# A change to a kernel

A Trainium2 kernel in Tile. Each change is traced through the code before it is run; then its result is given, and at the end why.

## The inputs

From the reference program:

~~~python
D_MODEL = 1024
BATCH = 1
SEQ = 512
DEPTH = 2
CHUNK = 64
HEAD_DIM = 64
N_MIX_HEADS = D_MODEL // HEAD_DIM
MEM_HEADS = 4
SELF_HEADS = N_MIX_HEADS - MEM_HEADS
SWA_KV_HEADS = 3
SWA_GROUP = SELF_HEADS // SWA_KV_HEADS
WINDOW = 128
WINDOW_CHUNKS = WINDOW // CHUNK
ROT_DIM = HEAD_DIM // 4
ROT_HALF = ROT_DIM // 2
ROPE_THETA = 500000.0
FOX_BLOCK = 128
MEM_LEN = 256
D_FF = ((8 * D_MODEL // 3 + 127) // 128) * 128
N_EXPERTS = 8
TOP_K = 2
EXPERT_BLOCK = 128
LN_EPS = 1e-5
NEG = -1e30
ATTN_SCALE = HEAD_DIM ** -0.5
DN_ALPHA = (2.0 * DEPTH) ** 0.25
DN_BETA = (8.0 * DEPTH) ** -0.25
N_SWA_LAYERS = (DEPTH + 1) // 2
N_FOX_LAYERS = DEPTH // 2
SWA_IN = (SELF_HEADS + 2 * SWA_KV_HEADS + MEM_HEADS) * HEAD_DIM
FOX_IN = (3 * SELF_HEADS + MEM_HEADS) * HEAD_DIM + SELF_HEADS
kernel_name = "hybrid_swa_fox_memxattn_deepnorm_moe"
_drawn_inputs = setup_inputs
def setup_inputs(seed: int = 0) -> dict:
    key = jax.random.key(seed)
    ks = jax.random.split(key, 20)
    nrm = jax.random.normal
    f32 = jnp.float32
    x = nrm(ks[0], (BATCH, SEQ, D_MODEL), f32)
    mem = nrm(ks[1], (BATCH, MEM_LEN, D_MODEL), f32)
    offset = jax.random.randint(ks[2], (BATCH, 1), 0, 1 << 16, dtype=jnp.int32)
    positions = offset + jnp.arange(SEQ, dtype=jnp.int32)[None, :]
    sd = D_MODEL ** -0.5
    sf = D_FF ** -0.5
    return {
        "x": x,
        "mem": mem,
        "positions": positions,
        "w_in_swa": nrm(ks[3], (N_SWA_LAYERS, D_MODEL, SWA_IN), f32) * sd,
        "attn_sinks": nrm(ks[4], (N_SWA_LAYERS, SELF_HEADS), f32) * 0.5,
        "w_in_fox": nrm(ks[5], (N_FOX_LAYERS, D_MODEL, FOX_IN), f32) * sd,
        "b_forget": jax.random.uniform(ks[6], (N_FOX_LAYERS, SELF_HEADS), f32, 1.0, 4.0),
        "w_mem_kv": nrm(ks[7], (DEPTH, D_MODEL, 2 * MEM_HEADS * HEAD_DIM), f32) * sd,
        "w_out": nrm(ks[8], (DEPTH, D_MODEL, D_MODEL), f32) * sd * DN_BETA,
        "ln_attn_g": 1.0 + 0.02 * nrm(ks[9], (DEPTH, D_MODEL), f32),
        "ln_attn_b": 0.02 * nrm(ks[10], (DEPTH, D_MODEL), f32),
        "w_ffn_in": nrm(ks[11], (N_SWA_LAYERS, D_MODEL, 2 * D_FF), f32) * sd,
        "w_ffn_out": nrm(ks[12], (N_SWA_LAYERS, D_FF, D_MODEL), f32) * sf * DN_BETA,
        "w_router": nrm(ks[13], (N_FOX_LAYERS, D_MODEL, N_EXPERTS), f32) * sd,
        "b_router": 0.01 * nrm(ks[14], (N_FOX_LAYERS, N_EXPERTS), f32),
        "w_exp_in": nrm(ks[15], (N_FOX_LAYERS, N_EXPERTS, D_MODEL, 2 * D_FF), f32) * sd,
        "w_exp_out": nrm(ks[16], (N_FOX_LAYERS, N_EXPERTS, D_FF, D_MODEL), f32) * sf * DN_BETA,
        "ln_ffn_g": 1.0 + 0.02 * nrm(ks[17], (DEPTH, D_MODEL), f32),
        "ln_ffn_b": 0.02 * nrm(ks[18], (DEPTH, D_MODEL), f32),
    }
def setup_inputs(seed=0):
    import zlib
    import numpy as np
    out = dict(_drawn_inputs(seed))
    spreads = {}
    factors = {'attn_sinks': 39.954, 'b_router': 3.446}
    for name, (base, spread) in spreads.items():
        noise = np.random.default_rng([zlib.crc32(name.encode()), seed]).standard_normal(out[name].shape)
        drawn = base * np.exp(spread * noise) if base else spread * noise
        out[name] = __import__('jax').numpy.asarray(drawn.astype(out[name].dtype))
    for name, factor in factors.items():
        out[name] = (out[name] * factor).astype(out[name].dtype)
    return out
~~~

## The kernel

This version passes the check below. Parts that the changes do not touch are left out, as marked.

~~~python
import math
from contextlib import ExitStack
import concourse.bass as bass
import concourse.tile as tile
from concourse import mybir
from concourse._compat import with_exitstack
FT = mybir.dt.float32
BF = mybir.dt.bfloat16
FH = mybir.dt.float16
I32 = mybir.dt.int32
AF = mybir.ActivationFunctionType
OP = mybir.AluOpType
AX = mybir.AxisListType
PSUM = bass.MemoryType.PSUM
D = 1024
S = 512
NT = S // 128
KD = D // 128
FF = 2816
KF = FF // 128
HD = 64
NH = 12
MH = 4
ML = 256
NEXP = 8
ALPHA = 4.0 ** 0.25
EPS = 1e-5
NEG = -1e30
INV_FREQ = [1.0, 0.1939227432012558, 0.03760603070259094, 0.007292664609849453,
            0.0014142135623842478, 0.00027424818836152554, 5.3182957344688475e-05, 1.0313385246263351e-05]
TWO_PI = 2.0 * math.pi
C1 = 6.28125
C2 = 1015.0 / 524288.0
C3 = TWO_PI - C1 - C2
PI_F = 3.1415925
MAGIC = 12582912.0
SW = 256.0
SX = 4.0
SM = 16.0
SA = 16.0
SQ = 8.0
SV = 8.0
SP = 4096.0
SG = 32768.0
DS = 1.0 / (SX * SW)
CS = HD ** -0.5 / (SQ * SQ)
CHUNK = 2096
PIECE = 1048
CAP = [156, 128, 148, 130, 140, 136, 168, 128]
TURN = [0, 6, 2, 5, 3, 4, 1, 7]
NDEEP = 4
LAST = NEXP - 1
CMAX = max(CAP)
FAR = 4096.0
NRAW = 3
PN = 2
KEEP = 1
PRE = 4
LDV = 2
NQK = 3
ORDS, ORDX = "WFSOTMLN", "wFSTMNLO"
SWAF = "k0+20 k1+21 k2+22 k3+23 00 10 01 11 02 12 - 03 13 - o o o o o"
FOXC = "vv vv q k hh h h - hh h h - hh h h - h h h h h h h h - - o o o oo -"
# ... lines 64 to 69 stand in the diff
GROUPS = ((0, 1024), (1024, 1024), (2048, 768))
class Weights:
    only = 0
    def __init__(self, nc, raw, hl):
        self.nc, self.raw, self.hl = nc, raw, hl
        self.first, self.chunks = [0], []
        self.dma, self.cut, self.hcut, self.hpos = 0, 0, 0, 0
        self.wait = []
        self.done = 0
        self.deep, self.more = None, 0
        self.from_ = 1 << 30
        self.piece = PIECE
        self.shut = True
    def widen(self, pool, n):
        self.deep, self.more = pool, n
    def add(self, *parts):
        for src, n in parts:
            assert n <= CHUNK
            self.chunks.append([src, n, None, None])
        self.first.append(len(self.chunks))
        return len(self.first) - 2
    def load(self):
        while self.dma < len(self.chunks):
            i = self.dma - self.from_
            if i >= 0 and self.shut:
                return
            pool, back = self.raw, NRAW
            if i >= NRAW:
                if self.deep is None:
                    return
                ring = NRAW + self.more
                pool = self.raw if i % ring < NRAW else self.deep
                back = ring
            if self.dma >= self.cut + back:
                return
            c = self.chunks[self.dma]
            t = c[2] = pool.tile([128, CHUNK], FT, name="raw", bufs=NRAW if pool is self.raw else self.more)
            src = c[0]() if callable(c[0]) else c[0]
            self.nc.sync.dma_start(split_like(t[:, :c[1]], src), src)
            self.dma += 1
            if self.only == self.dma:
                return
    def load_n(self, n):
        self.only = self.dma + n
        self.load()
        self.only = 0
    def upper(self, force):
        if self.hcut >= len(self.chunks):
            return False
        c = self.chunks[self.hcut]
        if c[3] is None:
            if self.hcut - NHL >= self.done:
                assert not force
                return False
            c[3] = [self.hl.tile([128, CHUNK], FH, name=n) for n in ("wh", "wl")]
        if c[2] is None:
            self.load()
            if c[2] is None:
                assert not force
                return False
        t, (h, l) = c[2], c[3]
        p, e = self.hpos, min(self.hpos + self.piece, c[1])
        self.nc.scalar.activation(h[:, p:e], t[:, p:e], AF.Copy, scale=SW)
        self.wait.append((t[:, p:e], h[:, p:e], l[:, p:e], e == c[1]))
        self.hpos = e
        if e == c[1]:
            self.hcut, self.hpos = self.hcut + 1, 0
        return True
    def lower(self):
        src, h, l, end = self.wait.pop(0)
        self.nc.vector.scalar_tensor_tensor(l, src, SW, h, op0=OP.mult, op1=OP.subtract)
        if end:
            self.cut += 1
            self.load()
    def tick(self, n=1, force=False):
        for _ in range(n):
            new = self.upper(force)
            if self.wait and (len(self.wait) > LAG or not new):
                self.lower()
    def need(self, i):
# ... lines 150 to 182 left out
def trunk_kernel(ctx, tc, x, mem, positions, w_in_swa, attn_sinks, w_in_fox, b_forget, w_mem_kv, w_out,
# ... lines 184 to 187 left out
    rawp = ctx.enter_context(tc.tile_pool(name="rawp", bufs=NRAW))
# ... lines 189 to 193 left out
    ps = ctx.enter_context(tc.tile_pool(name="ps", bufs=1, space=PSUM))
    ctx.enter_context(tc.manual_schedule())
    def bank(name="A"):
        return ps.tile([128, 512], FT, name="bk", tag="A", bufs=4)
    def bank2():
        return ps.tile([128, 2, 512], FT, name="bk2", tag="S", bufs=2)
# ... lines 200 to 321 left out
        R["before"] = base.tile([128, 128], BF, name="before")
        nc.vector.tensor_scalar(R["before"], jp, 0.0, None, op0=OP.is_gt)
# ... lines 324 to 334 left out
    def transposed(src, dst, t, before=lambda q: None):
# ... lines 336 to 453 left out
    def att_trans(it):
# ... lines 455 to 459 left out
        for j0 in range(0, nh * nkb, 4):
            n = min(4, nh * nkb - j0)
            b = bank().rearrange("p (k n) -> p k n", n=128)
            for j in range(n):
                hh, kb = divmod(j0 + j, nkb)
                nc.tensor.transpose(b[:, j, :], it["P"][:, hh, kb * 128:(kb + 1) * 128], identf)
            o = (slice(None), slice(j0, j0 + n))
# ... lines 467 to 486 left out
    class Att:
# ... lines 488 to 491 left out
        def step(self, it=None, fill=()):
# ... lines 493 to 506 left out
            if b:
                todo["T"] = lambda: lows.extend(att_trans(b))
# ... lines 509 to 1007 left out
    crow, room, full, spare, turn, first, before, ones, wr, br = [
        R[n] for n in ("crow", "room", "full", "spare", "turn", "first", "before", "ones", "wr", "br")]
# ... lines 1010 to 1047 left out
    def turn1(t):
        pT[t] = op.tile([128, 2, KD, 128], FH, name="P", bufs=3)
        transposed(xtok[:, t, :], (pT[t][:, 0], pT[t][:, 1]), 0, lambda q: pair(t, q))
# ... lines 1051 to 1070 left out
                                 start=i == 0, stop=i == t)
        c = slice(t0, t1)
        cross(posm[:, c], posm[:, c],
              pb[:, 32 + t0 * NEXP:32 + t1 * NEXP].rearrange("p (t e) -> p t e", e=NEXP), OP.add)
    def first_list(t0, t1):
        n = t1 - t0
        own = small.tile([128, NT, NEXP], FT, name="own")[:, :n]
        cross(own, posm[:, t0:t1], oh0[:, None, :].to_broadcast([128, n, NEXP]), OP.mult)
        nc.vector.tensor_reduce(pos0[:, t0:t1], own, axis=AX.X, op=OP.add)
        for t in range(t0, t1):
            nc.vector.tensor_scalar(oh_[0][:, t, :CAP[0]], iota_c[:, :CAP[0]], pos0[:, t:t + 1], None, op0=OP.is_equal)
    C0 = CAP[0]
    CM = min(C0, 128)
    xe_out = []
    def choose(js, ts):
        for j in js:
            i, k = divmod(j, KD)
            for t in ts:
                v = rows_of(i, t)[:, k // 4, k % 4 * 128:k % 4 * 128 + 128]
                o = xe_out[i][:, k // 4, k % 4 * CM:k % 4 * CM + CM]
                nc.tensor.matmul(o, v, oh_[0][:, t, :CM], start=k % 4 == 0 and t == 0, stop=t == NT - 1,
                                 skip_group_check=True)
                if C0 > CM:
                    o = xe_out[2][:, j * (C0 - CM):(j + 1) * (C0 - CM)]
                    nc.tensor.matmul(o, v, oh_[0][:, t, CM:C0], start=j == 0 and t == 0, stop=t == NT - 1,
                                     skip_group_check=True)
    def chosen_to(XA, i, parts, f):
        for q in parts:
            if q < 2:
                o, v = XA[i][:, 4 * q:4 * q + 4, :CM], xe_out[i][:, q, :4 * CM]
            elif C0 > CM:
                n = KD * (C0 - CM)
                o, v = XA[i][:, :, CM:C0], xe_out[2][:, i * n:i * n + n]
            else:
                continue
            f(o, v.rearrange("p (k c) -> p k c", k=o.shape[1]))
    oh_ = []
    def aside(t, h, k):
        if (t, h, k) == (2, 0, 3):
            route(0)
        if (t, h, k) == (3, 0, 3):
            route(1)
            ranks(0, 2, *rank_tmp())
        if (t, h, k) == (3, 0, 5):
            turn1(2)
        if (t, h, k) == (3, 1, 3):
            route(2)
            ranks(2, 3, *rank_tmp())
        if (t, h, k) == (3, 1, 11):
            oh_.append(op.tile([128, NT, CMAX], FH, name="PTh", bufs=2))
            pb3 = bank()
            choice(pb3)
            places_of(0, 3, pb3)
        if (t, h, k) == (3, 1, 15):
            xe_out.extend([bank2(), bank2(), bank()])
    def fox_all():
        yield from mem_items(Qm, KM1, VM1, op, 6)
        for p in range(4):
            yield from fox_items(p)
        for pair in zip(fox_items(4), fox_items(5)):
            yield from pair
        yield from (None,) * 3
    def fox_fills(n):
        for ch in n:
            if ch == "v":
                yield v_fill(vs.pop(0))
            if ch == "h":
                p, h, w = order.pop(0)
                yield qk_fill(p, w, 256 * h, 256 * h + 256)
            if ch in "qk":
                for h in range(2):
                    order.remove((0, h, int(ch == "k")))
                yield qk_fill(0, int(ch == "k"))
            if ch == "o":
                yield lambda: out_half(u_o1, mixT, gb1, *out_left.pop(0), turn1, aside)
    out_left = [(t, h) for t in range(NT) for h in range(2)]
    gb1 = ln_load(op, ln_attn_g[1], ln_attn_b[1])
    order = [(p, h, w) for p in range(4) for h in range(2) for w in (1, 0)]
    order += [(p, h, w) for h in range(2) for p in (4, 5) for w in (1, 0)]
    for it, n in zip(fox_all(), FOXC.split(), strict=True):
# ... lines 1151 to 1164 stand in the diff
    for i in range(NT):
        nc.tensor.matmul(pb[:, 64:64 + NEXP], ones, selb[:, i, :], start=i == 0, stop=i == NT - 1)
    choose(range(2 * KD), [NT - 1])
    fo.close()
    mix1.close()
    cx.close()
    deepx, dp = phase("rawd")
    W.widen(dp, NDEEP)
    W.load_n(PRE)
    mex, me = phase("moe")
    def small_t(name, shape, dt=FT):
        return me.tile(shape, dt, name=name)
    g4 = small_t("g4", V4)
    posS = small_t("posS", V3)
    XE = {}
    def blocks(s):
        return [(r, min(128, CAP[s] - r)) for r in range(0, CAP[s], 128)]
    def places(pool, col, c):
        oh = pool.tile([128, NT, CMAX], FH, name="oh", bufs=2)
        for t in range(NT):
            nc.vector.tensor_scalar(oh[:, t, :c], iota_c[:, :c], col(t), None, op0=OP.is_equal)
        return oh
    def fetch(pool, oh, n, rows_too=True):
        b = bank()
        idx = pool.tile([128, 2], I32, name="idx", bufs=2)
        to = pool.tile([128, 2], I32, name="to", bufs=2)
        rows = []
        for r, m in n:
            i = r // 128
            for t in range(NT):
                nc.tensor.matmul(b[:m, 2 * i:2 * i + 2], oh[:, t, r:r + m], tid[:, t, :], start=t == 0,
                                 stop=t == NT - 1)
        for r, m in n:
            i = r // 128
            if not rows_too:
                break
            nc.vector.tensor_copy(idx[:m, i:i + 1], b[:m, 2 * i:2 * i + 1])
            g = pool.tile([128, D], FT, name=f"xg{i}")
            nc.gpsimd.indirect_dma_start(out=g[:m, :], out_offset=None, in_=x2d,
                                         in_offset=bass.IndirectOffsetOnAxis(ap=idx[:m, i:i + 1], axis=0))
            rows.append(g)
        sums_at(pool, b, n, to)
        return rows, b, idx, to
    def sums_at(pool, b, n, to):
        w = pool.tile([128, 2], FT, name="tow", bufs=2)
        for r, m in n:
            i = r // 128
            nc.vector.scalar_tensor_tensor(w[:m, i:i + 1], b[:m, 2 * i + 1:2 * i + 2], 1.0, spare[:m, i:i + 1],
                                           op0=OP.subtract, op1=OP.mult)
            nc.vector.tensor_add(to[:m, i:i + 1], w[:m, i:i + 1], b[:m, 2 * i:2 * i + 1])
    def add_rows(y, to, i, m):
        nc.gpsimd.indirect_dma_start(out=total, out_offset=bass.IndirectOffsetOnAxis(ap=to[:m, i:i + 1], axis=0),
                                     in_=y[:m, :], in_offset=None, compute_op=OP.add)
    def flip(rows, n, xe):
        for (r, m), g in zip(n, rows):
            for q in range(2):
                b = bank().rearrange("p (k n) -> p k n", n=128)
                for k in range(4):
                    nc.tensor.transpose(b[:, k, :m], g[:m, (4 * q + k) * 128:(4 * q + k + 1) * 128],
                                        identf[:m, :m])
                o = (slice(None), slice(4 * q, 4 * q + 4), slice(r, r + m))
                high(xe[0][o], b[:, :, :m], SX)
                low(xe[1][o], b[:, :, :m], SX, xe[0][o])
    def gate_pair(pool, C, w, xe, act, i, tick, nj=2):
        wh, wl = w
        b = bank2()
        for jj in range(nj):
            f = slice(jj * 128, jj * 128 + 128)
            for s in range(2):
                for k in range(KD):
                    mm3(b[:, jj, s * C:s * C + C], wh[:, s, k, f], wl[:, s, k, f], xe[0][:, k, :C], xe[1][:, k, :C],
                        k == 0, k == KD - 1)
                tick()
        b = b[:, :nj]
        sa = pool.tile([128, 4, CMAX], FT, name="sa", bufs=nj)[:, :nj]
        j = slice(nj * i, nj * i + nj)
        def first():
            nc.scalar.activation(sa[:, :, :C], b[:, :, :C], AF.Silu, scale=DS)
        def second():
            nc.vector.scalar_tensor_tensor(sa[:, :, :C], b[:, :, C:2 * C], DS * SA, sa[:, :, :C], op0=OP.mult,
                                           op1=OP.mult)
        def third():
            high(act[0][:, j, :C], sa[:, :, :C])
        def fourth():
            low(act[1][:, j, :C], sa[:, :, :C], 1.0, act[0][:, j, :C])
        return first, second, third, fourth
    def down_group(C, w, act, acc, k0, kn, tick):
        wh, wl = w
        for d in range(4):
            f = slice(d * 128, d * 128 + 128)
            o = acc[d // 2][:, (d % 2) * C:(d % 2) * C + C]
            for k in range(kn):
                kk = k0 + k
                first = kk == 0 and d % 2 == 0
                lastk = kk == KF - 1
                nc.tensor.matmul(o, wh[:, k, f], act[0][:, kk, :C], start=first, stop=False, skip_group_check=True)
                nc.tensor.matmul(o, wh[:, k, f], act[1][:, kk, :C], start=False, stop=False, skip_group_check=True)
                nc.tensor.matmul(o, wl[:, k, f], act[0][:, kk, :C], start=False, stop=lastk, skip_group_check=True)
            tick()
    def blocks_of(C, u, n, c0, nb, xe, b, tick, passes=(0, 1, 2)):
        for kk in range(0, KD, 2):
            a = W.first[u] + kk // 2
            wh = W.need_high(a) if 2 not in passes else W.need(a)[0]
            wl = None if 2 not in passes else W.need(a)[1]
            for f in range(nb):
                o = b[:, f // 2, (f % 2) * C:(f % 2) * C + C]
                for k in (kk, kk + 1):
                    c = (k - kk) * n + c0 + f * 128
                    for p in passes:
                        w = (wl if p == 2 else wh)[:, c:c + 128]
                        nc.tensor.matmul(o, w, xe[p == 1][:, k, :C], start=p == 0 and k == 0 and f % 2 == 0,
                                         stop=p == 2 and k == KD - 1, skip_group_check=True)
            if nb == 4 or kk % 4:
                tick()
            if c0 + nb * 128 == n and 2 in passes:
                W.free(u, kk // 2 + 1)
    def quad(C, b, up, sa, act, j0, nb):
        v = b[:, :nb // 2, :2 * C].rearrange("p a (f c) -> p a f c", c=C)
        sv = sa[:, :nb, :C].rearrange("p (a f) c -> p a f c", f=2)
        j = slice(j0, j0 + nb)
        if not up:
            return [lambda: nc.scalar.activation(sv, v, AF.Silu, scale=DS)]
        return [lambda: nc.vector.scalar_tensor_tensor(sv, v, DS * SA, sv, op0=OP.mult, op1=OP.mult),
                lambda: high(act[0][:, j, :C], sa[:, :nb, :C]),
                lambda: nc.gpsimd.tensor_sub(act[1][:, j, :C], sa[:, :nb, :C], act[0][:, j, :C])]
    def down_wide(C, u, act, acc, k0, kn, tick):
        wh, wl = unit(u, D)
        for j in range(0, kn, 2):
            for d in range(KD):
                c = slice(d * 128, d * 128 + 128)
                o = acc[d // 2][:, (d % 2) * C:(d % 2) * C + C]
                for k in (j, j + 1):
                    kk = k0 + k
                    first = kk == 0 and d % 2 == 0
                    nc.tensor.matmul(o, wh[:, k, c], act[0][:, kk, :C], start=first, stop=False, skip_group_check=True)
                    nc.tensor.matmul(o, wh[:, k, c], act[1][:, kk, :C], start=False, stop=False, skip_group_check=True)
                    nc.tensor.matmul(o, wl[:, k, c], act[0][:, kk, :C], start=False, stop=kk == KF - 1,
                                     skip_group_check=True)
                if d % 4 == 3:
                    tick()
            if j + 2 < kn:
                W.free(u, j // 2 + 1)
    def rows_out(s, C, acc, g, to):
        yt = mx.tile([128, KD, CMAX], FT, name="yt")
        def lift(q):
            nc.scalar.activation(yt[:, 2 * q:2 * q + 2, :C], acc[q][:, :2 * C].rearrange("p (d c) -> p d c", c=C),
                                 AF.Copy, scale=1.0 / (SA * SW * SG))
        def turn_back(r, m, h, yr):
            i, c = r // 128, slice(512 * h, 512 * h + 512)
            b = bank()
            for d in range(4):
                nc.tensor.transpose(b[:m, d * 128:(d + 1) * 128], yt[:, 4 * h + d, r:r + m], identf)
            nc.scalar.activation(yr[:m, c], b[:m, :], AF.Identity, scale=g[:m, i:i + 1])
            if s == LAST - 1:
# ... lines 1319 to 1325 stand in the diff
        return steps
    def join(x, m, c, b, g, st):
        nc.vector.scalar_tensor_tensor(x[:m, c], b[:m, :], g, x[:m, c], op0=OP.mult, op1=OP.add)
        nc.vector.bn_stats(st, x[:m, c])
    def down_direct(C, w, act, acc, k0, kn, tick, cols=((0, 512),), between=None):
        wh, wl = w
        for c0, c1 in cols:
            o, c = (acc[0][:C, c0:c1] if len(acc) == 1 else acc[c0 // 256][:C, :256]), slice(c0, c1)
            for k in range(kn):
                kk = k0 + k
                a, b = act[0][:, kk, :C], act[1][:, kk, :C]
                nc.tensor.matmul(o, a, wh[:, k, c], start=kk == 0, stop=False, skip_group_check=True)
                nc.tensor.matmul(o, a, wl[:, k, c], start=False, stop=False, skip_group_check=True)
                nc.tensor.matmul(o, b, wh[:, k, c], start=False, stop=kk == KF - 1, skip_group_check=True)
                if k % 2:
                    tick()
            if between:
                between(c0, c1)
    def down_rows(pool, C, n, acc, put):
        yt = pool.tile([128, 4, CMAX], FT, name="yt")
        for q in range(2):
            nc.scalar.activation(yt[:, 2 * q:2 * q + 2, :C],
                                 acc[q][:, :2 * C].rearrange("p (d c) -> p d c", c=C), AF.Copy, scale=1.0 / (SA * SW))
        def later():
            for r, m in n:
                b = bank()
                for d in range(4):
                    nc.tensor.transpose(b[:m, d * 128:(d + 1) * 128], yt[:, d, r:r + m], identf)
                put(r, m, b)
        return later
    V2 = [128, NEXP, NEXP]
    a2, b2, c2 = small_t("a2", V2), small_t("b2", V2), small_t("c2", V2)
    cnt, key, slot, cntS, nits, cum8 = [small_t(n, [128, NEXP]) for n in ("cnt", "key", "slot", "cntS", "nits", "cum8")]
    ose = small_t("ose", V2)
    more = small_t("more", [128, NEXP, NT])
    toti = small_t("toti", [128, 1], I32)
    def look(o, m, v, tmp):
        cross(tmp, m, v[:, None, :].to_broadcast(V2), OP.mult)
        nc.vector.tensor_reduce(o, tmp, axis=AX.X, op=OP.add)
    top = small_t("top", [128, NEXP])
    over = small_t("over", [128, NEXP, NT])
    tot = small_t("tot", [128, 1])
    def beyond():
        nc.vector.max(out=top, in_=key)
        cross(over, top[:, :, None].to_broadcast([128, NEXP, NT]), full, OP.is_gt)
        nc.vector.tensor_reduce(tot, over.rearrange("p a b -> p (a b)"), axis=AX.X, op=OP.add)
        nc.vector.tensor_copy(toti, tot)
    def order_of():
        nc.vector.scalar_tensor_tensor(key, oh0, FAR * NEXP, first, op0=OP.mult, op1=OP.add)
        nc.vector.scalar_tensor_tensor(key, pb[:, 64:64 + NEXP], float(NEXP), key, op0=OP.mult, op1=OP.add)
        nc.vector.tensor_copy(cnt, pb[:, 64:64 + NEXP])
        cross(a2, key[:, None, :].to_broadcast(V2), key[:, :, None].to_broadcast(V2), OP.is_gt)
        nc.vector.tensor_reduce(slot, a2, axis=AX.X, op=OP.add)
        cross(ose, slot[:, None, :].to_broadcast(V2), turn[:, :, None].to_broadcast(V2), OP.is_equal)
        look(cntS, ose, cnt, b2)
        cross(more, cntS[:, :, None].to_broadcast([128, NEXP, NT]), room, OP.is_gt)
    def lower(o, v):
        nc.vector.tensor_scalar(o, v, SX, None, op0=OP.mult)
    XE[0] = XA
    chosen_to(XA, 0, range(3), lambda o, v: high(o, v, SX))
    chosen_to(XA, 1, range(2), lower)
    chosen_to(XA, 1, range(2, 3), lambda o, v: high(o, v, SX))
    xTx.close()
    eidf = small_t("eidf", [128, NEXP])
    eid = small_t("eid", [128, NEXP], I32)
    sel = [small_t("sel1", V3), small_t("sel2", V3)]
    t3 = small_t("t3", V3)
    pr = small_t("pr", [128, 8, NT])
    gt = small_t("gt", [128, 6, NT])
    gateE = small_t("gateE", V3)
    gateS = small_t("gateS", V3)
    parts = small_t("parts", [128, NT, NEXP, 3], FH)
    def chosen(o, i, v):
        cross(t3, sel[i], v, OP.mult)
        nc.vector.tensor_reduce(o, t3, axis=AX.X, op=OP.add)
    def lists():
        look(eidf, ose, iota8, a2)
        nc.vector.tensor_copy(eid, eidf)
        cross(g4, ose[:, None, :, :].to_broadcast(V4), posm[:, :, None, :].to_broadcast(V4), OP.mult)
        nc.vector.tensor_reduce(posS, g4, axis=AX.X, op=OP.add)
# ... lines 1406 to 1449 left out
    pend, calm = [], []
    def late_work():
        while pend:
            pend.pop(0)()
    def tick():
        if pend:
            pend.pop(0)()
        if calm:
            next(chores, None)
        W.tick(1 if W.hcut >= W.done + LEAD else 2)
    X = {}
    st6 = small_t("st6", [128, 2, 12])
    st7 = small_t("st7", [128, 24])
    def own_gates(s, oh, b):
        g = me.tile([128, 2], FT, name="gown", bufs=2)
        for r, m in blocks(s):
            i = r // 128
            o = b[:m, 8 + 3 * i:11 + 3 * i]
            for t in range(NT):
                nc.tensor.matmul(o, oh[:, t, r:r + m], parts[:, t, s, :], start=t == 0, stop=t == NT - 1)
        for r, m in blocks(s):
            i = r // 128
            o = b[:m, 8 + 3 * i:11 + 3 * i]
            nc.vector.tensor_reduce(g[:m, i:i + 1], o, axis=AX.X, op=OP.add)
        return g
    def residual(s, rows):
        X[s] = [me.tile([128, D], FT, name="x6"), rows[1]] if len(rows) > 1 else [rows[0]]
        for (r, m), x, o in zip(blocks(s), X[s], rows):
            nc.scalar.activation(x[:m, :], o[:m, :], AF.Copy, scale=ALPHA)
    def sums_of(s, idx):
        for i, (r, m) in enumerate(blocks(s)):
            nc.gpsimd.indirect_dma_start(out=X[s][i][:m, :], out_offset=None, in_=total,
                                         in_offset=bass.IndirectOffsetOnAxis(ap=idx[:m, i:i + 1], axis=0),
                                         compute_op=OP.add)
    def rows_done(s, i, st, to):
        m = blocks(s)[i][1]
        norm_rows(X[s][i][:m, :], st[:m, :], 1.0, gbx, m)
        nc.gpsimd.indirect_dma_start(out=out[0], out_offset=bass.IndirectOffsetOnAxis(ap=to[:m, i:i + 1], axis=0),
                                     in_=X[s][i][:m, :], in_offset=None, bounds_check=S - 1, oob_is_err=False)
    def token_sums(t):
        nc.gpsimd.dma_start(xtok[:, t, :], total[t * 128:(t + 1) * 128, :], accum_op=OP.add)
    mvs = small_t("mvs", [128, NT, 2])
    lnw = small_t("lnw4", [128, 4, NT])
    def stats(t):
        st = small.tile([128, 12], FT, name="st")
        for h in range(2):
            nc.vector.bn_stats(st[:, 6 * h:6 * h + 6], xtok[:, t, 512 * h:512 * h + 512])
        nc.vector.bn_aggr(mvs[:, t, :], st)
    def norm_out(t, gb):
        centred(xtok[:, t, :], mvs[:, t, 0:1], lnw[:, 3, t:t + 1], gb, 128)
        nc.scalar.dma_start(out[0, t * 128:(t + 1) * 128, :], xtok[:, t, :])
    jobs = {}
    def at(s, i, f):
        jobs.setdefault((s, i), []).append(f)
    L6 = LAST - 1
    at(L6 - 1, 9, lambda: residual(L6, rows))
    at(L6, 5, lambda: sums_of(L6, at_[L6][0]))
    for t in range(NT):
        at(L6, 5, lambda t=t: token_sums(t))
        at(L6, 7 if t < 2 else 8, lambda t=t: stats(t))
        at(L6, 10 + t, lambda t=t: norm_out(t, gbx))
    at(L6, 9, lambda: inverse(lnw, mvs[:, :, 1], 1.0))
    at(L6, 9, lambda: residual(LAST, rows))
    for i in range(len(blocks(L6))):
        at(LAST, 11 + i, lambda i=i: rows_done(L6, i, st6[:, i, :], at_[L6][1]))
    g7 = small_t("g7", [128, 1])
    at(LAST, 2, lambda: nc.vector.tensor_scalar(g7[:CAP[LAST]], G[LAST][:CAP[LAST], 0:1],
                                              1.0 / (SA * SW * SG), None, op0=OP.mult))
    at(LAST, 4, lambda: sums_of(LAST, at_[LAST][0]))
    at_, G = {}, {}
    yl = xtok[:, 0, :]
    for s in range(NEXP):
        C = CAP[s]
        act = [mx.tile([128, KF, CMAX], FH, name=f"act{i}", bufs=1) for i in range(2)]
        halves_of = [(u_ei[s][2 * g + up], n, c, min(4, (n - c) // 128), up, (c0 + c) // 128)
                     for g, (c0, n) in enumerate(GROUPS) for up in range(2) for c in range(0, n, 512)]
        sas = {}
        for i, (u, n, c, nb, up, j0) in enumerate(halves_of):
            if not up:
                sas[j0] = mx.tile([128, 4, CMAX], FT, name="sa", bufs=2)
            if (s, i) == (0, 0):
                ahead = [bank2(), bank2()]
                for v, b in zip(halves_of[:2], ahead):
                    blocks_of(C, *v[:4], XE[s], b, lambda: None, (0, 1))
            if s == 0 and i < 2:
                b = ahead[i]
                blocks_of(C, u, n, c, nb, XE[s], b, tick, (2,))
# ... lines 1537 to 1543 stand in the diff
                G[0] = own_gates(0, oh0_, bank())
            if (s, i) == (0, 2):
                oh0_ = places(me, lambda t: pos0[:, t:t + 1], CAP[0])
            if (s, i) == (0, 3):
                _, _, *at_[0] = fetch(me, oh0_, blocks(0), False)
            if s + 1 < NEXP:
                if i == 2:
                    oh = places(me, lambda t: posS[:, t, s + 1:s + 2], CAP[s + 1])
                if i == 4:
                    rows, _, *at_[s + 1] = fetch(me, oh, blocks(s + 1))
                if i == (6 if s else 10):
                    G[s + 1] = own_gates(s + 1, oh, bank())
                if i == 8:
                    ready(s + 1, rows)
            for f in jobs.get((s, i), ()) if i < 11 else ():
                f()
        if s < LAST:
            acc = [bank() for _ in range(4)]
            for gi, u in enumerate(u_eo[s]):
                kn = min(4, KF - 4 * gi)
                down_wide(C, u, act, acc, 4 * gi, kn, tick)
                W.free(u)
                for f in jobs.get((s, 11 + gi), ()):
                    f()
            pend.extend(rows_out(s, C, acc, G[s], at_[s][1]))
        else:
            for gi, u in enumerate(u_eo[s]):
                h, (k0, kn) = gi // 3, KG[gi % 3]
                if k0 == 0:
                    acc = [bank() for _ in range(1 + h)]
                last = k0 + kn == KF
                def rest(c0, c1, acc=acc, h=h):
                    for q in range(c0, c1, 256):
                        c, i = slice(512 * h + q, 512 * h + q + 256), 2 * h + q // 256
                        v = acc[1][:, :256] if h and q else acc[0][:, q:q + 256]
                        pend.append(lambda c=c, i=i, v=v: (join(X[s][0], C, c, v, g7[:C, :], st7[:C, 6 * i:6 * i + 6]),
                                                           nc.scalar.activation(yl[:C, c], v[:C], AF.Identity, scale=g7[:C])))
                    if h:
                        late_work()
                down_direct(C, unit(u, 512), act, acc, k0, kn, tick, ((0, 256), (256, 512)) if h else ((0, 512),),
                            rest if last else None)
                W.free(u)
                for f in jobs.get((s, 11 + gi), ()):
                    f()
    late_work()
    rows_done(LAST, 0, st7, at_[LAST][1])
    mxx.close()
    nit = nc.values_load(toti[0:1, 0:1], min_val=0, max_val=NEXP * NT,
                         skip_runtime_bounds_check_because="a count of blocks, at most four for each expert")
    lx, lp = phase("over")
    with tc.If(nit > 0, preferred_fallthrough_block=False):
        C = CAP[LAST]
        itc = lp.tile([128, 1], FT, name="itc")
        nc.gpsimd.memset(itc, 0.0)
        add_rows(yl, at_[LAST][1], 0, C)
        with tc.For_i(0, nit) as _:
            z = lp.tile([128, 8, NEXP], FT, name="z")
            nc.vector.tensor_reduce(nits, more, axis=AX.X, op=OP.add)
            look(cum8, upto8, nits, c2)
            nc.vector.tensor_scalar(z[:, 0], cum8, itc, None, op0=OP.is_le)
            nc.vector.tensor_reduce(z[:, 1, 0:1], z[:, 0], axis=AX.X, op=OP.add)
            nc.vector.tensor_scalar(z[:, 2], iota8, z[:, 1, 0:1], None, op0=OP.is_equal)
            nc.vector.tensor_sub(z[:, 3], cum8, nits)
            cross(z[:, 3], z[:, 3], z[:, 2], OP.mult)
            nc.vector.tensor_reduce(z[:, 1, 1:2], z[:, 3], axis=AX.X, op=OP.add)
            nc.vector.tensor_sub(z[:, 1, 1:2], itc, z[:, 1, 1:2])
            cross(z[:, 4], crow, z[:, 2], OP.mult)
            nc.vector.tensor_reduce(z[:, 1, 2:3], z[:, 4], axis=AX.X, op=OP.add)
            nc.vector.scalar_tensor_tensor(z[:, 1, 2:3], z[:, 1, 1:2], 128.0, z[:, 1, 2:3], op0=OP.mult, op1=OP.add)
            cross(z[:, 5], eidf, z[:, 2], OP.mult)
            nc.vector.tensor_reduce(z[:, 1, 3:4], z[:, 5], axis=AX.X, op=OP.add)
            ei = lp.tile([128, 2], I32, name="ei")
            nc.vector.tensor_copy(ei[:, 0:1], z[:, 1, 3:4])
            nc.vector.tensor_scalar(z[:, 6], iota8, z[:, 1, 3:4], None, op0=OP.is_equal)
            nc.vector.tensor_scalar(itc, itc, 1.0, None, op0=OP.add)
            pc = lp.tile([128, NT, NEXP], FT, name="pc")
            pq = lp.tile([128, NT], FT, name="pq")
            cross(pc, posS, wide(z[:, 2]), OP.mult)
            nc.vector.tensor_reduce(pq, pc, axis=AX.X, op=OP.add)
            nc.vector.tensor_scalar(pq, pq, z[:, 1, 2:3], None, op0=OP.subtract)
# ... lines 1624 to 1641 left out
                r = rawp.tile([128, CHUNK], FT, name="raw", bufs=NRAW)
# ... lines 1643 to 1699 left out
~~~

## The check

Each version is built for the chip and then run in the instruction-level simulator with its race detector on. The run must end, and the outputs must be finite and agree with the reference within bounds. A version can fail by a data race, a semaphore race, a deadlock, NaN or inf, wrong values, a read of memory that it has not written, or a refusal by the build. The simulator fills memory that was never written with NaN and refuses most reads of bytes that still belong to an earlier tile. Tile gives a tile its slot at its first write; tiles of one tag take their slots in the order in which the code first writes them, while other ready work may be reordered; a deadlock over slots is found when the kernel is built.

## Change 1, to the kernel above

~~~diff
--- before.py
+++ after.py
@@ -64,6 +64,7 @@
 BO = "m0mm1m23"
 NHL = 7
 LAG = 1
+REST = 2
 LEAD = 6
 QUADS = KF // 4
 KG = ((0, 8), (8, 7), (15, 7))
@@ -1151,14 +1152,13 @@
         att.step(it, list(fox_fills(n)))
     assert not order and not vs
     finish(u_o1, mixT, gb1, out_left, turn1, aside)
+    turn1(NT - 1)
     first_list(0, NT - 1)
-    turn1(NT - 1)
-    choose(range(0, 8), range(3))
     pb = bank()
     route(NT - 1, pb)
     for _ in range(4):
         W.upper(True)
-    choose(range(8, 2 * KD), range(3))
+    choose(range(2 * KD), range(3))
     ranks(NT - 1, NT, *rank_tmp())
     places_of(NT - 1, NT, pb)
     first_list(NT - 1, NT)
@@ -1319,7 +1319,7 @@
                 join(X[s][i], m, c, b, g[:m, i:i + 1], st6[:m, i, 6 * h:6 * h + 6])
             if h:
                 add_rows(yr, to, i, m)
-        steps = [lambda: (lift(0), lift(1)), lambda: (lift(2), lift(3))]
+        steps = [lambda: (lift(0), lift(1)), lambda: (lift(2), lift(3))] + [lambda: None] * REST
         for r, m in blocks(s):
             yr = mx.tile([128, D], FT, name="yr", bufs=2)
             steps += [lambda r=r, m=m, h=h, yr=yr: turn_back(r, m, h, yr) for h in range(2)]
@@ -1537,7 +1537,8 @@
             else:
                 b = bank2()
                 blocks_of(C, u, n, c, nb, XE[s], b, tick)
-            pend.extend(quad(C, b, up, sas[j0], act, j0, nb))
+            rest = quad(C, b, up, sas[j0], act, j0, nb)
+            pend[:] = pend + rest if i else rest + pend
             if (s, i) == (0, 3):
                 calm.append(True)
             if (s, i) == (0, 9):
~~~

### Trace

1. Hunks.
- Hunk 1: adds the constant `REST = 2`.
- Hunk 2: `turn1(NT - 1)` moves ahead of `first_list(0, NT - 1)`. `choose(range(0, 8), range(3))` is removed and the later call covers `range(2 * KD)`. Touches `pT` (tag "P", bufs=3), `oh_[0]`, `pos0`, `xe_out`, `pb` (PSUM tag "A", bufs=4).
- Hunk 3: `rows_out` gets two empty steps between the lifts and the `turn_back` steps. Touches the order in `pend`.
- Hunk 4: at `i == 0` the `quad` steps go to the front of `pend`. Touches `sa` (bufs=2), PSUM tags "S" (bufs=2) and "A".

2. Swap of `turn1(3)` and `first_list(0, 3)`. `first_list` reads `posm[:, 0:3]` and `oh0`, and writes `own`, `pos0`, `oh_[0]`. `turn1` reads `xtok[:, 3]` and writes `pT[3]`. `posm[:, 0:3]` comes from `places_of(0, 3, pb3)` in `aside`, inside `finish`, ahead of both. `oh0`'s writer and `pair` are left out. `oh_[0]` is still written before the first `choose`.

3. Does the merged `choose` break accumulation? The order j = 0..15, t = 0..2 is the old two calls joined. `start=k % 4 == 0 and t == 0` fires once per bank of `xe_out[0]` and `xe_out[1]` (k = 0, 4). `start=j == 0 and t == 0` fires once for `xe_out[2]`, whose columns run to 16·28 = 448 ≤ 512. The Trainium skill, "PSUM — Partial Sum Buffer", states that a first matmul clears written-bits for its own bank only, so `route`'s starts in `pb` leave these groups alone.

4. Does the new first-write order of tag "A" deadlock? `xe_out[2]` was first written at j=0, before `pb`. Now it follows `pb`'s first write in `route(3, pb)`. After `turn1`'s banks drain, `pb` and `xe_out[2]` are live: 2 of 4 slots. `route` is left out, so any bank it takes is not counted. `xe_out[0..1]` take both "S" slots later than before, which only shortens their lives.

5. Ticks per half. `blocks_of` runs kk = 0, 2, 4, 6 with `if nb == 4 or kk % 4: tick()`. `halves_of` has 12 entries: 4 + 4 + 4 over `GROUPS`. The 768 group gives nb = 4, 2, so entries 9 and 11 have 2 ticks and the rest have 4. `up` is false at i = 0, 1, 4, 5, 8, 9.

6. End of expert s. The `up` steps of i=11 drain in the first three ticks of `down_wide` (first unit: 2 j × 2 = 4 ticks). They are needed only at kk = 20, 21, in the last unit. `pend` is empty when `rows_out` extends it with L01, L23, N, N and then T steps: 4 for CAP > 128, 2 for CAP = 128.

7. Expert s+1, case CAP[s] > 128 (s = 0, 2, 3, 4, 5, 6).
- i=0 pops L01, L23, N, N. Then `pend` = [Silu0, T00, T01, T10, T11].
- i=1 pops Silu0, T00, T01, T10, leaving [T11, Silu1].
- i=2 calls `b = bank2()`, and its matmuls for kk=0 are issued before the first tick.

Are both "S" slots busy? b0 is released by Silu0, issued at the first tick of i=1, so b2 gets that slot. i=2 pops T11 and Silu1, which releases b1 before i=3. i=3 pops the three steps of `quad` 2, the first releasing b2 before i=4. The front insertion is what puts Silu0 in i=1: appended, Silu0 would sit behind four T steps.

8. Case CAP[s] = 128 (s = 1). i=1 pops Silu0, T00, T01; i=2 pops Silu1. For s=0, `pend` starts as `[]`, so `rest + pend` equals the old extend.

9. `sa` order. Silu0 writes `sas[0]` in i=1 and Silu1 writes `sas[4]` in i=2. Their multiplies pop in i=3 and i=4, after the writes. `sas[8]`'s first write is in i=5, after `sas[0]`'s last read in i=3.

10. Tag "A". All four `acc` banks are read by the lifts at ticks 1 and 2 of i=0, before any `turn_back` calls `bank()`. `yr` has 2 tiles for 2 slots.

11. Do the delayed `add_rows` calls pass a reader of `total`? The last one, in T11, is now traced at the first tick of i=2. `sums_of(L6)` and `token_sums` run at (6, 5), after s=5's T11 at (6, 2). `sums_of(LAST)` runs at (7, 4), after s=6's T11. `rows_done(L6)` reads `st6` at (7, 11+), after the joins.

12. Are `to` and `gown` (bufs=2) overwritten early? For s up to 5, `to` of s is last read by i=2 of s+1, and `fetch` for s+2 writes at i=4. `G[s]` is last read by i=2, and `own_gates` for s+2 writes at i=6. Both slots are free in time. `yt` is next written an expert later.

13. Weighing. Slicing `pend[:] =` keeps the list that `tick` closes over, and every producer is still traced before its reader. No fault follows from the printed lines. The riskiest new access is the `bank2()` write at i=2 while T steps are still pending. It is closed by `rest + pend` at `i == 0`, which issues Silu0 in i=1. A pass is expected.

Verdict before the run: it passes the check (chance of passing: 88 in 100).

### Result

The version passed the check.

## Why change 1 passed

A near version deadlocked:

~~~text
DeadlockException: Deadlock detected!
Tile bk2_11282 (needed by I-11283, InstMatmult from kernel.py::1275) is waiting for a slot of tag 'S' of pool 'ps' (bufs=2); all of that tag's slots are held by bk2_11032, bk2_11145.
Tile raw_11322 (needed by I-11323, InstDMACopy from kernel.py::109) is waiting for a slot of tag 'raw' (without tag= or offset=, a tile's tag is its name) of pool 'rawp' (bufs=3); all of that tag's slots are held by raw_10886, raw_11242, raw_11280.
If the tiles on a line above must be live at the same time, raise bufs= for their tag or give some of them another tag.
  line 1696, in kernel: with tile.TileContext(nc) as tc:
~~~

From that version to this one:

~~~diff
--- before.py
+++ after.py
@@ -65,5 +65,5 @@
 NHL = 7
 LAG = 1
-REST = 3
+REST = 2
 LEAD = 6
 QUADS = KF // 4
@@ -1538,5 +1538,6 @@
                 b = bank2()
                 blocks_of(C, u, n, c, nb, XE[s], b, tick)
-            pend.extend(quad(C, b, up, sas[j0], act, j0, nb))
+            rest = quad(C, b, up, sas[j0], act, j0, nb)
+            pend[:] = pend + rest if i else rest + pend
             if (s, i) == (0, 3):
                 calm.append(True)
~~~

The exposed place is tag "S" (`bufs=2`) at the start of an expert that follows one with `CAP` above 128. The rule comes from the code and the message: a `bank2()` tile takes its slot at its first matmul, and under `tc.manual_schedule()` the reader that frees a slot must not stand behind work that itself follows that matmul on TensorE.

The near version has `REST = 3` and `pend.extend(quad(...))`. `rows_out` then leaves 2 + 3 + 4 = 9 steps, while halves 0 and 1 give 8 ticks. The `Silu` of half 0 is tenth, behind the last `turn_back`, so the first matmul of half 2 meets both slots held, and that `turn_back`'s transposes follow it on TensorE, while its activation stands ahead of the `Silu` on ScalarE. This fits "bk2_11282 ... is waiting for a slot of tag 'S'"; the holders `bk2_11032` and `bk2_11145` are likely halves 0 and 1. The `raw` wait is likely a consequence of the stalled engines. The build gave no program.

Here the list has 2 + 2 + 4 = 8 steps, and `pend[:] = pend + rest if i else rest + pend` makes that `Silu` the fifth pop, at the first tick of half 1. `REST = 2` with the plain append: not run. The pass settles nothing about the chip.

The trace in hindsight. The forecast was right. Step 7 decided it: it ran `pend` by hand and found Silu0 popped at the first tick of i=1, before the third `bank2()` tile is written.

Step 9 is true at "`sas[0]`'s last read in i=3". `quad` 2 has three steps and is queued after i=2; i=2 popped T11 and Silu1, so those steps pop in i=3, and the number holds. Step 6 is false at "drain in the first three ticks": i=11 has only 2 ticks for the three steps of `quad` 10, so one is left over and the steps of i=11 pop at ticks 2 to 4 of `down_wide`; `pend` is still empty when `rows_out` extends it. Step 4 is false in part: only `xe_out[0]` takes its "S" slot later, since `xe_out[1]` is first written at j=8, after the same work as before.

Step 7's "appended, Silu0 would sit behind four T steps" holds, but that form with `REST = 2` is not run. Steps 2 and 4 rested on left-out lines (`oh0`'s writer, `pair`, `route`); the pass settles them for the simulator.

To carry over. When steps are added to or reordered in a deferred queue that is popped one per tick, count pops against ticks. Check that the step which frees a slot of a two-slot PSUM tag is issued before the first write of the third tile of that tag.
